# A change to a kernel

A Trainium2 kernel in raw Bass. Each change is traced through the code before it is run; then its result is given, and at the end why.

## The inputs

From the reference program:

~~~python
D_MODEL = 1024
BATCH = 1
SEQ = 1024
DEPTH = 1
DEC_BATCH = 8
DEC_SEQ = 8
PAST_LEN = 1024
PAGE_SIZE = 128
HEAD_DIM = 64
NSA_HEADS = 8
NSA_KV_HEADS = 2
NSA_GROUP = NSA_HEADS // NSA_KV_HEADS
NSA_W = NSA_HEADS * HEAD_DIM
NSA_KV_W = NSA_KV_HEADS * HEAD_DIM
CMP_LEN = 32
CMP_STRIDE = 16
CMP_HID = 128
SLC_BLOCK = 64
SLC_TOPK = 16
WINDOW = 512
RET_HEADS = 4
RET_W = RET_HEADS * HEAD_DIM
RET_CHUNK = 64
MEM_HEADS = 4
MEM_W = MEM_HEADS * HEAD_DIM
N_MEM = 256
MIX_W = NSA_W + RET_W + MEM_W
IN_SIZES = (NSA_W, 2 * NSA_KV_W, 2 * NSA_KV_W, 2 * NSA_KV_W, 3 * NSA_HEADS, NSA_W, RET_W, RET_W, RET_W, RET_W, MEM_W, MEM_W)
IN_W = 2 * NSA_W + 6 * NSA_KV_W + 3 * NSA_HEADS + 4 * RET_W + 2 * MEM_W
Q_BLOCK = 128
ROPE_BASE = 10000.0
EPS = 1e-6
NEG_INF = -1e30
SCALE = HEAD_DIM ** -0.5
kernel_name = 'hymba_nsa_retention_decoder_step'
_drawn_inputs = setup_inputs
def setup_inputs(seed: int = 0) -> dict:
    key = jax.random.key(seed)
    ks = jax.random.split(key, 24)
    f32 = jnp.float32
    nrm = lambda k, s, sc: jax.random.normal(k, s, f32) * sc
    n_pages = PAST_LEN // PAGE_SIZE
    n_used = DEC_BATCH * n_pages
    n_pool = n_used + n_used // 4
    wb = min(WINDOW, PAST_LEN)
    page_table = jax.random.permutation(ks[8], n_pool)[:n_used].reshape(DEC_BATCH, n_pages).astype(jnp.int32)
    return {
        'x_prompt': nrm(ks[0], (BATCH, SEQ, D_MODEL), 1.0),
        'mem_prompt': nrm(ks[1], (BATCH, N_MEM, D_MODEL), 1.0),
        'x_sample': nrm(ks[2], (DEC_BATCH, DEC_SEQ, D_MODEL), 1.0),
        'cache_nsa_cmp': nrm(ks[3], (DEPTH, n_pool, PAGE_SIZE, 2, NSA_KV_HEADS, HEAD_DIM), 1.0),
        'cache_nsa_slc': nrm(ks[4], (DEPTH, n_pool, PAGE_SIZE, 2, NSA_KV_HEADS, HEAD_DIM), 1.0),
        'cache_nsa_win': nrm(ks[5], (DEPTH, DEC_BATCH, wb, 2, NSA_KV_HEADS, HEAD_DIM), 1.0),
        'state_ret': nrm(ks[6], (DEPTH, DEC_BATCH, RET_HEADS, HEAD_DIM, HEAD_DIM), 1.0),
        'cache_mem': nrm(ks[7], (DEPTH, DEC_BATCH, N_MEM, 2, MEM_HEADS, HEAD_DIM), 1.0),
        'page_table': page_table,
        'ln_mix': 1.0 + nrm(ks[9], (DEPTH, D_MODEL), 0.05),
        'w_in': nrm(ks[10], (DEPTH, D_MODEL, IN_W), D_MODEL ** -0.5),
        'cmp_pe': nrm(ks[11], (DEPTH, 2, CMP_LEN, HEAD_DIM), 0.1),
        'cmp_w1': nrm(ks[12], (DEPTH, 2, CMP_LEN * HEAD_DIM, CMP_HID), (CMP_LEN * HEAD_DIM) ** -0.5),
        'cmp_b1': nrm(ks[13], (DEPTH, 2, CMP_HID), 0.02),
        'cmp_w2': nrm(ks[14], (DEPTH, 2, CMP_HID, HEAD_DIM), CMP_HID ** -0.5),
        'ret_gn': 1.0 + nrm(ks[15], (DEPTH, RET_W), 0.05),
        'ln_mem': 1.0 + nrm(ks[16], (DEPTH, D_MODEL), 0.05),
        'w_mem_kv': nrm(ks[17], (DEPTH, D_MODEL, 2 * MEM_W), D_MODEL ** -0.5),
        'w_out': nrm(ks[18], (DEPTH, MIX_W, D_MODEL), MIX_W ** -0.5),
        'ln_final': 1.0 + nrm(ks[19], (D_MODEL,), 0.05),
    }
def setup_inputs(seed=0):
    import zlib
    import numpy as np
    out = dict(_drawn_inputs(seed))
    spreads = {}
    factors = {'cache_nsa_cmp': 2.764,
     'cache_nsa_slc': 4.878,
     'cmp_pe': 5.637,
     'cmp_b1': 8.0,
     'ret_gn': 4.299,
     'cache_mem': 3.24}
    for name, (base, spread) in spreads.items():
        noise = np.random.default_rng([zlib.crc32(name.encode()), seed]).standard_normal(out[name].shape)
        drawn = base * np.exp(spread * noise) if base else spread * noise
        out[name] = jnp.asarray(drawn.astype(out[name].dtype))
    for name, factor in factors.items():
        out[name] = (out[name] * factor).astype(out[name].dtype)
    return out
~~~

## The kernel

This version passes the check below. Parts that the changes do not touch are left out, as marked.

~~~python
import numpy as np
import concourse.bass as bass
from concourse import mybir
F32 = mybir.dt.float32
F32R = mybir.dt.float32r
BF16 = mybir.dt.bfloat16
I32 = mybir.dt.int32
ALU = mybir.AluOpType
ACT = mybir.ActivationFunctionType
AX = mybir.AxisListType
D = 1024
T = 1024
NDB, DS = 8, 8
NS_TOK = NDB * DS
PAST, PAGE, NPOOL = 1024, 128, 80
NPG = PAST // PAGE
HD = 64
QT = T // 128
NT = QT + 1
NM = 256
WIN = 512
INW = 3352
KT = D // 128
SCALE = HD ** -0.5
EPS = 1e-6
# ... lines 26 to 32 stand in the diff
    return NS_TOK if n == QT else 128
def tile_col(n):
    return 128 * n if n <= QT else T + NS_TOK + 128 * (n - NT)
def constants():
# ... lines 37 to 46 left out
    rb, rs = r // 64, r % 8
    new = []
    for p in range(4):
        j = np.arange(64)
        new.append(np.where((j[None, :] // 8 == 2 * p + rb[:, None]) & (j[None, :] % 8 <= rs[:, None]), 0.0, NEG))
    winh = np.where(np.arange(8)[None, :] <= rs[:, None], NEG, 0.0)
    c["c_mask"] = np.concatenate([causal, tail] + cmpm + new + [winh], axis=1).astype(f)
    half = HD // 2
# ... lines 55 to 61 left out
    dd = np.concatenate([dq, dk], axis=1)
    c["c_rope"] = np.concatenate([(dd[:, :, None] * cs[:, None, :]).reshape(-1, 256), (dd[:, :, None] * sn[:, None, :]).reshape(-1, 256)], axis=1).astype(f)
    m_le_n = (q <= k).astype(f)
    same_b = (q // 8 == k // 8).astype(f)
    c["c_ret"] = np.concatenate([m_le_n, (m_le_n * same_b), (q // 64 == k // 64).astype(f)], axis=1).astype(f)
# ... lines 67 to 71 left out
    c["c_col"] = np.stack(dec + selkv + selh + selb + [rs], axis=1).astype(f)
    c["c_sum"] = ((r[:, None] // 32 == r[None, :] // 32) & (rs[:, None] == rs[None, :])).astype(f)
# ... lines 74 to 86 left out
class Link:
    def __init__(self, eng, sem):
        self.eng, self.sem, self.n = eng, sem, 0
    def do(self, ins):
        self.n += 1
        ins.then_inc(self.sem, 1)
    def wait(self):
        self.eng.wait_ge(self.sem, self.n)
    def step(self, ins):
        self.do(ins)
        self.wait()
def build(nc, io):
# ... lines 99 to 101 left out
    def S(name):
        if name not in sem:
            sem[name] = nc.alloc_semaphore(name)
        return sem[name]
    hD = nc.dram_tensor("h_scratch", [T + NS_TOK, INW], F32, kind="Internal").ap()
    oD = nc.dram_tensor("o_scratch", [NDB * 64, 3 * HD], F32, kind="Internal").ap()
# ... lines 108 to 117 left out
    new_mem = io["new_mem"][0, 0].rearrange("m a h d -> m (a h d)")
# ... lines 119 to 123 left out
    ident = fix("ident", [128, 128])
# ... lines 125 to 130 left out
    OC = fix("OC", [128, NT, 256])
    oc_end = fix.at
    small = fix("small", [128, 160])
# ... lines 134 to 137 left out
    HST = 4
# ... lines 139 to 184 left out
    rsq = rg("rsq", [128, 256])
# ... lines 186 to 191 left out
    gnb = rg("gnb", [128, 256])
# ... lines 193 to 208 left out
    P = [rp(f"P{i}", [128, T]) for i in range(2)]
# ... lines 210 to 231 left out
    VM = rp("VM", [128, 2, 256])
# ... lines 233 to 241 left out
    SG = ru("SG", [128, 2, NPG, 256])
    MK = nc.alloc_sbuf_tensor_at("s_MK", [128, 4, 2, 512], F32, offset=sg_at)
    wg_at = ru.at
    WG = ru("WG", [128, 2, 4, 256])
# ... lines 246 to 254 left out
    PC = ru("PC", [128, 64])
    pw_at = ru.at
    PW = ru("PW", [128, WIN + 64])
# ... lines 258 to 264 left out
    qs = rq("qs", [NS_TOK, 4, 2, HD])
# ... lines 266 to 271 left out
    OMs = ru("OMs", [128, 2, HD])
    OSp = [ru(f"OSp{i}", [128, 3, HD]) for i in range(2)]
# ... lines 274 to 280 left out
    on_s = ru("on_s", [NS_TOK, 8, 3, HD])
    om_s = ru("om_s", [NS_TOK, 4, HD])
# ... lines 283 to 302 left out
    UNITS = [(i, l) for i, g in BLOCKS for l in (range(4 * g, 4 * g + 4) if g < 4 else (16, 17))]
    NV = len(UNITS)
# ... lines 305 to 319 left out
    sm_before = [sum(per_unit(l) for _, l in UNITS[:v]) for v in range(NV)]
    D_ORDER = [QT] + sorted(range(QT), key=lambda i: of_tile[i][-1])
    NITEM = NDB // 2 + 1
# ... lines 323 to 331 stand in the diff
        return 128 * (t // 4), 256 * (t % 4)
    def trunk():
        jobs, steps, late = [], [], []
# ... lines 335 to 341 left out
        steps.extend([("x", 0), ("split_a", ("w", 0)), ("hl", 0), ("split_b", ("w", 0))])
        jobs.append((0, 0))
        late.append(0)
        steps.extend([("job_a", 0), ("x", 1), ("job_b", 0), ("ss", 0), ("hl", 1), ("ss", 1)])
        for n in range(2, NT + 2):
            steps.append(("x", n))
            steps.append(("hl", n))
            if n == 2:
                steps.extend([("split_a", ("w", 1)), ("split_b", ("w", 1))])
# ... lines 351 to 354 left out
            steps.extend([("rs", n - 2), ("ss", n)])
            if n == 6:
                steps.extend([("split_a", ("c", 0)), ("split_b", ("c", 0))])
# ... lines 358 to 369 left out
        steps.extend([("rs", NT), ("rs", NT + 1)])
# ... lines 371 to 384 left out
        groups += [[("r_fin", 0), ("r_s_out", 0), ("load_k", 0)], [], [], [], [], [("ktr", 0), ("ktr", 1)], [("ktr", 2), ("ktr", 3)], [("ktr", 4), ("maskb", 0)], [("qtr", 0), ("qtr", 1)], [("qtr", 2)]]
        fill = []
        for j in range(2, NCH):
            tiles = (NT, NT + 1) if j in MEM_CHUNKS else range(NT)
            for i, t in enumerate(tiles):
                if j + 1 < NCH and i == (0 if j in MEM_CHUNKS else 4):
                    steps.append(("split_a", ("w", j + 1)))
                if j + 1 < NCH and i == (1 if j in MEM_CHUNKS else 5):
# ... lines 393 to 396 left out
                if groups:
                    group = groups.pop(0)
                    steps.extend(group)
# ... lines 400 to 405 stand in the diff
    proj_jobs, b_steps = trunk()
    ring = [e for what, e in b_steps if what == "split_b"]
    ring_at = {e: 2 * k for k, e in enumerate(ring)}
    def by_act(j):
        return j in ACT_CHUNKS
    def evac_count(q, act):
        return sum(by_act(j) == act for j, _ in proj_jobs[:q + 1])
    def wait_evac(eng, q):
        act = by_act(proj_jobs[q][0])
        eng.wait_ge(S("h_evac_act") if act else S("h_evac_dve"), evac_count(q, act))
    last_job, first_job = {}, {}
    for q, (j, t) in enumerate(proj_jobs):
        last_job[j] = q
        first_job.setdefault(j, q)
    def wait_stored(eng, q):
        for i in range(HST):
            eng.wait_ge(S(f"h_out{i}"), 16 * len(range(i, q + 1, HST)))
# ... lines 423 to 445 left out
    def split_hi(act, e, halves):
        for half in halves:
            m = ring_at[e] + half
            act.wait_ge(S(f"w_in{half}"), 16 * (m // 2 + 1))
            if half == 0 and e[0] == "w" and e[1] >= 2:
                act.wait_ge(S("h_mm"), last_job[e[1] - 2] + 1)
# ... lines 452 to 454 left out
            if e[0] == "w":
                for k in range(4):
                    nc.scalar.activation(hi[:, k], raw[:, k], ACT.Copy, scale=split_gain(e, 4 * half + k)).then_inc(S("w_hi"), 1)
            else:
                nc.scalar.copy(hi, raw).then_inc(S("w_hi"), 1)
    def split_lo(dve, e, halves):
        for half in halves:
# ... lines 462 to 464 left out
            if e[0] == "w":
                for k in range(4):
                    dve.wait_ge(S("w_hi"), before + k + 1)
                    ins = nc.vector.scalar_tensor_tensor(out=lo[:, k], in0=raw[:, k], scalar=split_gain(e, 4 * half + k), in1=hi[:, k].bitcast(F32), op0=ALU.mult, op1=ALU.subtract)
# ... lines 469 to 485 left out
        ch, cl = tile_col(t) + (NS_TOK if t > QT else 0), tile_col(t) - (NS_TOK if t > QT else 0)
# ... lines 487 to 495 left out
    def x_split(n, g, dst):
        at = tile_col(n) + (NS_TOK if n > QT and dst is xhi or n == QT and dst is xlo else -NS_TOK if n > QT else 0)
        return (xhi if n == QT else dst)[:, 4 * g:4 * g + 4, at:at + tile_rows(n)]
    def sp_trunk(sp):
# ... lines 500 to 510 left out
        for what, n in b_steps:
# ... lines 512 to 521 left out
            elif what == "gather" and n == NDB // 2:
                sp.wait_ge(S("c_regroup"), 4 * n)
                wait_stored(sp, last_job[0])
                sp.dma_start(G[0:64].rearrange("c p a k d -> c p (a k d)"),
                             hD[0:T, C_KVC:C_KVC + 256].rearrange("(c p) n -> c p n", p=16)).then_inc(S("g_new"), 16)
            elif what == "load_rc":
                sp.wait_ge(S("c_regroup"), 2 * NIDX)
                sp.dma_start(retc[:], io["c_ret"]).then_inc(S("r_const"), 16)
                sp.dma_start(gnb[:], io["ret_gn"].to_broadcast([128, 256])).then_inc(S("r_const"), 16)
                wait_stored(sp, last_job[4])
# ... lines 532 to 546 left out
            elif what == "r_s_out":
                sp.wait_ge(S("r_ns"), 4)
                for i in range(4):
                    pr, par = i // 2, i % 2
                    q = slice(64 * par, 64 * par + 64)
                    sp.dma_start(io["new_ret_s"][0, :, 2 * pr + par].rearrange("b d e -> d b e"), BDs[q, :, pr, q]).then_inc(S("r_stout"), 16)
            elif what == "load_k":
# ... lines 554 to 560 stand in the diff
                sp.dma_start(mraw[:], io["c_mask"]).then_inc(S("p_m"), 16)
# ... lines 562 to 568 stand in the diff
            sp.wait_ge(S("r_rope"), n - 1)
        r = tile_rows(n)
        sp.dma_start(rr[n % 2][0:r], hD[128 * n:128 * n + r, C_QR:C_QR + 768]).then_inc(S(f"r_in{n % 2}"), 16)
        sp.dma_start(rt[n % 2][0:r], io["c_rope"][128 * n:128 * n + r, :]).then_inc(S(f"r_in{n % 2}"), 16)
    def load_q(sp, i):
# ... lines 574 to 579 left out
        for j in range(2):
            sp.dma_start(qd[par[i]][64 * j:64 * j + 64], qD[:, 128 * i:128 * i + 128].rearrange("(h d) t -> d h t", d=HD)).then_inc(S(f"p_q{par[i]}"), 16)
    def pool_trunk(pool):
        ch = Link(pool, S("r_pool"))
# ... lines 584 to 586 left out
        pool.dma_start(pD[:, :, 0:1], io["page_table"].rearrange("b (p o q) -> (b p) o q", o=1, q=1).to_broadcast([NDB * NPG, NPG, 1]), allow_slow_non_contiguous=True).then_inc(S("row_in"), 16)
# ... lines 588 to 593 left out
        ch.step(pool.tensor_tensor(rowf[:], rowf[:], colc[:, 18:19].to_broadcast([128, NDB // 2]), ALU.add))
        ch.step(pool.tensor_copy(rowi[1][:], rowf[:]))
        for what, n in b_steps:
            if what == "gather" and n < NDB // 2:
                if n >= 1:
                    pool.wait_ge(S("c_regroup"), 4 * n)
                pool.indirect_dma_start(G[:].rearrange("c p a k d -> c (p a k d)"), None,
                                        io["cache_nsa_cmp"][0].rearrange("o (c p) a k d -> (o c) (p a k d)", p=16),
                                        bass.IndirectOffsetOnAxis(ap=rowi[1][:, n:n + 1], axis=0)).then_inc(S("g_in"), 16)
# ... lines 603 to 612 left out
            elif what == "ev":
# ... lines 614 to 617 left out
                if turned(j, t):
                    at, tok = turned_parts(j, t)
                    at += 256 * Q_CHUNKS.index(j)
                    pool.dma_start(qD[at:at + 128, tok:tok + 256], hst[n % HST][:, 0:256]).then_inc(S(f"h_out{n % HST}"), 16)
                    continue
                dst = new_mem[128 * (t - NT):128 * (t - NT) + 128, c:c + w] if j in MEM_CHUNKS else hD[128 * t:128 * t + r, c:c + w]
                pool.dma_start(dst, hst[n % HST][0:r, 0:w]).then_inc(S(f"h_out{n % HST}"), 16)
# ... lines 625 to 656 left out
    def rope(pool, ch, n):
# ... lines 658 to 669 left out
        ch.wait()
        ch.do(pool.tensor_tensor(o[:, :, 0], rtmp[0:r, 0], rtmp[0:r, 1], ALU.subtract))
        pool.tensor_tensor(o[:, :, 1], rtmp[0:r, 2], rtmp[0:r, 3], ALU.add).then_inc(S("r_rope"), 1)
    def rstd(t):
        return small[0:tile_rows(t), 48 + t:49 + t]
    def pe_trunk(pe):
# ... lines 676 to 740 left out
        nc.tensor.transpose(bank(7, 2 * KT), graw[:], ident[0:2 * KT, 0:2 * KT]).then_inc(S("gain_tr"), 1)
        for what, n in b_steps:
            if what == "x":
# ... lines 744 to 747 left out
                for g in range(2):
# ... lines 749 to 751 left out
                    for k in range(4):
                        l = nc.tensor.transpose(bank(4 + i % 4)[:, 128 * k:128 * k + r], xraw[n % NX][0:r, 128 * (4 * g + k):128 * (4 * g + k) + 128], ident[0:r, 0:r])
                    l.then_inc(S("x_tr"), 1)
            elif what == "rrow":
                pe.wait_ge(S("x_rs"), QT)
                pe.wait_ge(S("c_lo"), 4 * NIDX)
                for t in range(QT):
                    l = nc.tensor.transpose(bank(4 + t // 4)[:, 128 * (t % 4):128 * (t % 4) + 128], rstd(t).to_broadcast([128, 128]), ident[:])
# ... lines 760 to 769 left out
            elif what == "pe":
                pe.wait_ge(S("c_const"), 64)
                pe.wait_ge(S("x_lo"), 2 * (NT + 2))
                nc.tensor.transpose(bank(7, 32), pe_raw[:], ident[0:32, 0:32]).then_inc(S("c_pe"), 1)
# ... lines 774 to 781 left out
            elif what == "r_o":
                r_output(pe, n)
            elif what == "r_o2":
                pe.wait_ge(S("r_ns"), 1)
# ... lines 786 to 791 stand in the diff
                    for pr in range(2):
                        for m in range(2):
                            l = nc.tensor.transpose(bank(4)[:, 256 * pr + 128 * m:256 * pr + 128 * m + 128], Kmt[:, m, 128 * pr:128 * pr + 128], ident[:])
                else:
                    for j in range(4):
                        l = nc.tensor.transpose(bank(4 + n)[:, 128 * j:128 * j + 128], Ktok[:, n // 2, 4 * (n % 2) + j, :], ident[:])
# ... lines 798 to 801 left out
    def ct_views(c, dst):
        r = irows(item(c // 4)[0])
        return (dst[c % 2][:, :, 0:2 * r].rearrange("p k (v c) -> p k v c", v=2),
                bank(4 + c % 2).rearrange("p (k v c) -> p k v c", k=2, v=2)[:, :, :, 0:r])
    def pe_views(c, dst):
        v, g = c // 4, c % 4
        return dst[c % 2][:, :, 256:258], pe_t[:, 16 * v:16 * v + 16].rearrange("p (l k) -> p k l", l=2)[:, 2 * g:2 * g + 2, :]
# ... lines 809 to 818 left out
    def act_trunk(act):
        act.dma_start(ident[:], io["c_ident"]).then_inc(S("ident_in"), 16)
# ... lines 821 to 829 left out
        for what, n in b_steps:
            if what == "ss":
# ... lines 832 to 835 left out
                nc.scalar.activation(xsq[0:r, :], xraw[n % NX][0:r, :], ACT.Square, accum_out=small[0:r, n:n + 1]).then_inc(S("x_ss"), 1)
            elif what == "rs":
                r = tile_rows(n)
                act.wait_ge(S("x_ms"), n + 1)
                nc.scalar.activation(small[0:r, 32 + n:33 + n], small[0:r, 16 + n:17 + n], ACT.Sqrt).then_inc(S("x_sd"), 1)
            elif what == "hl":
                hi(n)
            elif what == "rrow":
                act.wait_ge(S("c_kv"), kv_count(NIDX - 1))
                for g in range(2):
                    act.wait_ge(S("rrow_tr"), g + 1)
# ... lines 847 to 852 stand in the diff
                if t == QT:
                    act.wait_ge(S("h_fold"), sum(by_act(k) and u == QT for k, u in proj_jobs[:n + 1]))
                    src = dst[:, 0:w_n[j]]
                else:
                    act.wait_ge(S("h_mm"), n + 1)
# ... lines 858 to 864 stand in the diff
                    nc.scalar.activation(dst[:, 0:256], src, ACT.Silu, scale=rstd(t)).then_inc(S("h_evac_act"), 1)
            elif what == "tr":
                if n >= 2:
                    act.wait_ge(S("c_mm"), n - 1)
                if n < 8:
# ... lines 870 to 872 left out
                    dst, src = pe_views(n, cthi)
                    nc.scalar.copy(dst, src).then_inc(S("c_peh"), 1)
                act.wait_ge(S("c_tr"), n + 1)
                dst, src = ct_views(n, cthi)
                nc.scalar.copy(dst, src).then_inc(S("c_hi"), 1)
            elif what == "gelu":
# ... lines 879 to 886 left out
                nc.scalar.activation(hid[n % 2][:, 0:m, 0:63], bank(6, 64 * m).rearrange("p (g c) -> p g c", c=64)[:, :, 0:63],
                                     ACT.Gelu_apprx_tanh, bias=small[:, 64 + v:65 + v]).then_inc(S("c_gelu"), 1)
# ... lines 889 to 901 left out
            elif what == "r_fin":
                act.wait_ge(S("r_ve"), 1)
                nc.scalar.activation(small[:, 116:152], small[:, 80:116], ACT.Sqrt).then_inc(S("r_sd"), 1)
            elif what == "qtr":
# ... lines 906 to 908 left out
            elif what == "ktr":
                act.wait_ge(S("p_ktr"), n + 1)
                for kv in range(2):
                    hv, _, src = k_views(n, kv)
                    nc.scalar.copy(hv, src).then_inc(S("p_khi"), 1)
    def dve_trunk(dve):
        ch = Link(dve, S("x_dve"))
# ... lines 916 to 936 left out
        for what, n in b_steps:
            if what == "ss":
                r = tile_rows(n)
                dve.wait_ge(S("x_ss"), n + 1)
                nc.vector.tensor_scalar(small[0:r, 16 + n:17 + n], small[0:r, n:n + 1], 1.0 / D, EPS, ALU.mult, ALU.add).then_inc(S("x_ms"), 1)
                if n == 1:
                    dve.wait_ge(S("const_in"), 16)
                    dve.wait_ge(S("ident_in"), 16)
                    nc.vector.tensor_copy(identb[:], ident[:]).then_inc(S("identb"), 1)
            elif what == "rs":
                r = tile_rows(n)
                dve.wait_ge(S("x_sd"), n + 1)
                ch.step(nc.vector.reciprocal(small[0:r, 48 + n:49 + n], small[0:r, 32 + n:33 + n]))
                rsqrt_polish(dve, ch, small[0:r, 48 + n:49 + n], small[0:r, 16 + n:17 + n], small[0:r, 64 + n:65 + n])
                nc.vector.tensor_copy(small[0:r, 64 + n:65 + n], small[0:r, 48 + n:49 + n]).then_inc(S("x_rs"), 1)
# ... lines 952 to 955 left out
            elif what == "ev" and proj_jobs[n][1] == QT:
# ... lines 957 to 960 left out
                dst, at = hst[n % HST][0:NS_TOK, 0:w_n[j]], 512 * (n % 4)
                ch.step(nc.vector.tensor_copy(dst, psum[NS_TOK:2 * NS_TOK, at:at + w_n[j]]))
                if by_act(j):
                    nc.vector.tensor_tensor(dst, dst, job_out(n), ALU.add).then_inc(S("h_fold"), 1)
                else:
                    ch.step(nc.vector.tensor_tensor(dst, dst, job_out(n), ALU.add))
                    nc.vector.tensor_scalar(dst, dst, rstd(QT), None, ALU.mult).then_inc(S("h_evac_dve"), 1)
            elif what == "ev" and not by_act(proj_jobs[n][0]):
# ... lines 969 to 972 left out
                dst = hst[n % HST][0:tile_rows(t), 0:w_n[j]]
                if turned(j, t):
                    _, tok = turned_parts(j, t)
                    dve.wait_ge(S("rrow"), 2)
                    nc.vector.tensor_tensor(dst, job_out(n), rrow[:, tok:tok + 256], ALU.mult).then_inc(S("h_evac_dve"), 1)
                else:
                    nc.vector.tensor_scalar(dst, job_out(n), rstd(t), None, ALU.mult).then_inc(S("h_evac_dve"), 1)
            elif what == "tr":
                dve.wait_ge(S("c_hi"), n + 1)
                if n < 8:
                    dst, src = pe_views(n, ctlo)
                    hv, _ = pe_views(n, cthi)
                    nc.vector.tensor_tensor(dst, src, hv.bitcast(F32), ALU.subtract).then_inc(S("c_pel"), 1)
                dst, src = ct_views(n, ctlo)
                hv, _ = ct_views(n, cthi)
                nc.vector.tensor_tensor(dst, src, hv.bitcast(F32), ALU.subtract).then_inc(S("c_lo"), 1)
# ... lines 989 to 991 left out
            elif what == "gelu":
                u, v = item(n)
                if u == 0:
                    dve.wait_ge(S("c_mm"), 4 * n + 4)
                    nc.vector.tensor_tensor(small[:, 64 + v:65 + v], psum[:, 512 * 6 + 256:512 * 6 + 257], b1[:, v:v + 1], ALU.add).then_inc(S("c_bias"), 1)
# ... lines 997 to 1009 left out
                rv.finish()
            elif what == "ktr":
                for kv in range(2):
# ... lines 1013 to 1019 stand in the diff
            elif what == "maskb":
                dve.wait_ge(S("p_m"), 16)
                nc.vector.tensor_copy(maskb[:], mraw[:]).then_inc(S("p_maskb"), 1)
    KV_BANKS = (5, 6, 4, 5)
    def r_transposes(pe, n):
# ... lines 1025 to 1032 left out
        for i in range(4):
            l = nc.tensor.transpose(bank(4)[:, 128 * i:128 * i + r], ro[n % 2][0:r, 128 * i:128 * i + 128], ident[0:r, 0:r])
# ... lines 1035 to 1082 left out
    class retention_dve:
        def __init__(self, dve):
            self.dve, self.ch = dve, Link(dve, S("r_dve"))
        def start(self):
            dve = self.dve
            self.ch.step(nc.vector.memset(small[:, 80:116], 1.0))
# ... lines 1089 to 1103 left out
        def norm(self, n):
# ... lines 1105 to 1108 left out
            oc = OC[0:r, n].rearrange("p (h e) -> p h e", h=4)
            mu, var = small[0:r, 152:156], small[0:r, 80 + 4 * n:84 + 4 * n]
            ch.step(nc.vector.tensor_reduce(out=mu, in_=o, op=ALU.add, axis=AX.X))
            ch.step(nc.vector.tensor_scalar(mu, mu, 1.0 / HD, None, ALU.mult))
# ... lines 1113 to 1119 stand in the diff
            if n < QT:
                for pr in range(2):
                    o = 512 * 4 + 128 * pr
# ... lines 1123 to 1125 left out
                ch.step(nc.vector.tensor_tensor(kvt[:, 0:2], kvt[:, 0:2], BD[:], ALU.add))
# ... lines 1127 to 1129 left out
            else:
                for g in banks:
# ... lines 1132 to 1134 left out
                    for i in range(4):
                        ch.do(nc.vector.tensor_tensor(kvt[:, i], psum[:, o + 128 * i:o + 128 * i + 128], bdm, ALU.mult))
                    ch.wait()
                    ch.step(nc.vector.tensor_tensor(kvt[:], kvt[:], BDs[:, 2 * g:2 * g + 2].rearrange("p b r e -> p (b r) e"), ALU.add))
                    for pr in range(2):
                        l = nc.vector.tensor_scalar(BDs[:, 2 * g:2 * g + 2, pr], kvt[:].rearrange("p (b r) e -> p b r e", b=2)[:, :, pr], colc[:, 2 + pr:3 + pr], None, ALU.mult)
                    l.then_inc(S("r_ns"), 1)
                    dve.wait_ge(S("r_ns"), g + 1)
        def finish(self):
            dve, ch = self.dve, self.ch
            v, sd, rs = small[:, 80:116], small[:, 116:152], small[:, 116:152]
            nc.vector.tensor_scalar(v, v, 1.0 / HD, EPS, ALU.mult, ALU.add).then_inc(S("r_ve"), 1)
            dve.wait_ge(S("r_sd"), 1)
            ch.step(nc.vector.reciprocal(rs, sd))
            rsqrt_polish(dve, ch, rs, v, small[:, 0:36])
# ... lines 1150 to 1157 stand in the diff
        ch.step(nc.vector.tensor_scalar(tmp, tmp, -0.5, 1.5, ALU.mult, ALU.add))
        last = nc.vector.tensor_tensor(y, y, tmp, ALU.mult)
        if done is None:
# ... lines 1161 to 1171 left out
    def softmaxes(v):
        i, l = UNITS[v]
        base, at = 1024 * ((v + 1) % 2), sm_before[v]
        if l >= 16:
            m = l - 16
            return [(at + j, 24 + 2 * m + j, 3, 2 * m + j, 0, NM, [(base + 512 * j, NM)], 256 * j) for j in range(2)]
        g, j = l // 4, l % 2
        h, k0 = g + 4 * j, 0 if l % 4 < 2 else max(0, i - WIN // 128)
        n = 128 * (i + 1 - k0)
        halves = [(base, n)] if n <= 512 else [(base, n // 2), (base + 512, n // 2)]
        if l % 4 < 2:
            return [(at, 6 * g + j, 0, h, 0, n, halves, 0)]
        if k0 == 0:
            halves = [(base + NC, n)] if n + NC <= 512 else [(base + NC, n // 2), (base + 512 + NC, n // 2)]
            c_at = base
        else:
            c_at = base + 512 + (n // 2 if i == QT - 1 else 448)
        return [(at, 6 * g + 2 + j, 1, h, k0, n, halves, 0), (at + 1, 6 * g + 4 + j, 2, h, 0, 64, [(c_at, NC)], 640)]
    def score_parts(v):
        i, l = UNITS[v]
        if l < 16 and l % 4 >= 2:
            (_, _, _, h, k0, n, halves, _), (_, _, _, _, _, _, ((c_at, _),), _) = softmaxes(v)
# ... lines 1194 to 1205 left out
        for _, _, b, h, _, _, views, _ in softmaxes(v):
# ... lines 1207 to 1211 left out
    def tiles_of(v):
        return [(a, k, 128) for a, s in enumerate(softmaxes(v)) for k in range((s[5] + 127) // 128)]
# ... lines 1214 to 1229 left out
    def schedule():
        chunks, steps, waiting, outs = [], [], [], []
        act_of, turn, ranks = [], [0], {}
        def add(c):
# ... lines 1234 to 1353 left out
    for what, n in p_steps:
# ... lines 1355 to 1364 left out
    def sm_count(v):
        return softmaxes(v)[-1][0] + 1
# ... lines 1367 to 1376 left out
    def y_out(n, jj):
        t = D_ORDER[n]
        dst = io["y_prompt"][0, 128 * t:128 * t + 128, :] if t < QT else io["y_sample"].rearrange("b s d -> (b s) d")
        return dst if jj is None else dst[:, 512 * jj:512 * jj + 512]
    def sp_attend(sp):
# ... lines 1382 to 1399 left out
        sp.dma_start(kvn[0:NS_TOK], srows[:, C_KVS:C_KVS + 512]).then_inc(S("s_const"), 16)
        sp.dma_start(csum[:], io["c_sum"]).then_inc(S("s_const"), 16)
        sp.dma_start(cblk[:], io["c_blk"]).then_inc(S("s_const"), 16)
# ... lines 1403 to 1408 stand in the diff
        for what, n in p_steps:
            if what == "load_q":
                load_q(sp, n)
# ... lines 1412 to 1419 left out
            elif what == "load_fin":
                sp.wait_ge(S("o_out"), 16 * (NPAIR + 2))
                for b in range(NDB):
                    sp.dma_start(on_s[DS * b:DS * b + DS], oD[64 * b:64 * b + 64, :].rearrange("(h s) (r d) -> s h r d", s=DS, d=HD)).then_inc(S("on_in"), 16)
# ... lines 1424 to 1430 left out
            elif what == "load_m":
                t = D_ORDER[n]
                if n == 0:
                    sp.wait_ge(S("p_qs"), 3 * (QT - 1))
                    sp.wait_ge(S("s_mxo"), 16)
                    sp.dma_start(gf[:], io["ln_final"].rearrange("(o n) -> o n", o=1).to_broadcast([128, D])).then_inc(S("d_const"), 16)
# ... lines 1437 to 1440 left out
            elif what == "load_x":
                t = D_ORDER[n]
                if n == 0:
                    sp.wait_ge(S("p_qk"), NV)
# ... lines 1445 to 1459 left out
    def pe_attend(pe, finish):
# ... lines 1461 to 1467 left out
        def qk(v):
# ... lines 1469 to 1480 left out
            for _, _, b, h, k0, n, views, _ in softmaxes(v):
# ... lines 1482 to 1504 left out
        def transposes(c):
# ... lines 1506 to 1529 left out
            elif kind[0] == "sq":
# ... lines 1531 to 1535 left out
                for pr in range(2):
                    l = nc.tensor.transpose(o[:, 384 + 64 * pr:448 + 64 * pr], qms[:, 128 * pr:128 * pr + 128], ident[0:64, 0:64])
            elif kind[0] == "mk":
                b = kind[1]
                pe.wait_ge(S(f"m_in{b // 4}"), 64)
                for pr in range(2):
                    for m in range(2):
                        l = nc.tensor.transpose(o[:, 256 * pr + 128 * m:256 * pr + 128 * m + 128], MKs[b // 4][:, b % 4, m, 128 * pr:128 * pr + 128], ident[:])
# ... lines 1544 to 1550 left out
            elif kind[0] == "mt":
                g = kind[1]
                pe.wait_ge(S("m_exp"), g + 1)
                for m in range(2):
                    l = nc.tensor.transpose(o[:, 128 * m:128 * m + 128], PM[:, 128 * m:128 * m + 128], ident[:])
# ... lines 1556 to 1561 left out
            elif kind[0] == "kt":
# ... lines 1563 to 1567 left out
                for j in range(4):
                    src = SG[:, k // 2, 4 * (k % 2) + j, 0:128] if k < 4 else WG[:, k - 4, j, 0:128]
                    l = nc.tensor.transpose(o[:, 128 * j:128 * j + 128], src, ident[:])
# ... lines 1571 to 1590 left out
            elif kind[0] == "st":
                _, p, part = kind
                pe.wait_ge(S("s_exp"), 3 * p + (2 if part == 2 else 3))
                for j, (k, w) in enumerate(S_CHUNKS[part]):
                    l = nc.tensor.transpose(o[0:w, 128 * j:128 * j + 128], s_prob(k, w), ident[:])
            else:
# ... lines 1597 to 1608 left out
                for k in range(4):
                    for b, rows in pair:
                        nc.tensor.matmul(o[rows, 256:384], PTS[:, 8 + k, rows], WG[:, b, k, 128:256], start=k == 0, stop=False, skip_group_check=True)
# ... lines 1612 to 1622 stand in the diff
            else:
                sides = [[(p, k, w) for p, (_, k, w) in enumerate(p_chunks[pair[0]][2])]] * 2
            for m in range(len(sides[0])):
                for j in range(2):
# ... lines 1627 to 1629 left out
                    _, num, b, h, k0, keys = softmaxes(vj)[a][0:6]
# ... lines 1631 to 1634 left out
                    kv = HD * (h // 4)
                    val = VM[:, k, HD * h:HD * h + HD] if b == 3 else VC[0:w, NDB, kv:kv + HD] if b == 2 else V[:, b, k0 + k, kv:kv + HD]
# ... lines 1637 to 1658 left out
        for what, n in p_steps:
# ... lines 1660 to 1680 left out
    def sample_copy(eng, copy, c, sem):
        kind, src = p_chunks[c], bank(4 + c % 3)
        eng.wait_ge(S("p_tr"), c + 1)
        if kind[0] == "mk":
            copy(KTm[:, kind[1] % 4], src.rearrange("p (r m) -> p r m", r=2)).then_inc(sem, 1)
        elif kind[0] == "mt":
            copy(PTM[:], src[:, 0:256].rearrange("p (j c) -> p j c", j=2)).then_inc(sem, 1)
        elif kind[0] == "kt":
            k = kind[2]
            copy(KTs[:, k // 2, 512 * (k % 2):512 * (k % 2) + 512] if k < 4 else KTw[:, k - 4, :], src).then_inc(sem, 1)
        elif kind[0] == "sw":
            copy(PW[:, 0:WIN], src).then_inc(sem, 1)
        else:
            part = S_CHUNKS[kind[2]]
            w, n = part[0][1], len(part)
            copy(PTS[0:w, part[0][0]:part[0][0] + n, :], src[0:w, 0:128 * n].rearrange("p (j c) -> p j c", j=n)).then_inc(sem, 1)
# ... lines 1697 to 1706 left out
    kv_copies = [(io["new_cmp_p"][0, 0].rearrange("t a k d -> t (a k d)"), kv_rows(C_KVC)),
                 (io["new_slc_p"][0, 0].rearrange("t a k d -> t (a k d)"), kv_rows(C_KVS)),
                 (io["new_win_p"][0, 0].rearrange("t a k d -> t (a k d)"), kv_rows(C_KVW)[T - WIN:T]),
                 (io["new_cmp_s"][0].rearrange("b t a k d -> (b t) (a k d)"), kv_new(C_KVC)),
# ... lines 1711 to 1717 stand in the diff
            dst = (PC[:, 0:63], PW[:], PSl[:])[j]
            nc.scalar.activation(dst, dst, ACT.Exp, bias=snb[:, 4 + j:5 + j], scale=SCALE, accum_out=ssm[:, 4 + j:5 + j]).then_inc(S("s_exp"), 1)
        for what, n in p_steps:
            if what == "sm":
# ... lines 1722 to 1729 left out
                for s in softmaxes(v):
                    g = s[0]
                    dst = P[v % 2][:, s[7]:s[7] + s[5]]
                    if len(s[6]) == 2:
                        dst = dst.rearrange("p (a b) -> p a b", a=2)
                    nc.scalar.activation(dst, s_view(s), ACT.Exp, bias=nb[:, g % NNB:g % NNB + 1],
                                         accum_out=ssum[:, par[i], s[1]:s[1] + 1]).then_inc(S("p_exp"), 1)
            elif what == "t":
                kind = p_chunks[n]
                if kind[0] == "x":
                    act.wait_ge(S("p_tr"), n + 1)
                    if kind[1] < 2:
                        act.wait_ge(S("p_qk"), NV)
# ... lines 1743 to 1763 left out
            elif what == "me":
                act.wait_ge(S("m_nb"), n + 1)
                nc.scalar.activation(PM[:], PM[:], ACT.Exp, bias=snb[:, n:n + 1], scale=SCALE, accum_out=ssm[:, n:n + 1]).then_inc(S("m_exp"), 1)
# ... lines 1767 to 1776 left out
            elif what == "y":
                r = tile_rows(D_ORDER[n])
                for jj in range(2):
# ... lines 1780 to 1782 left out
                    nc.scalar.activation(y_half(yo, n, jj), y_half(yt, n, jj), ACT.Square, accum_out=small[0:r, n + 80 * jj:n + 80 * jj + 1]).then_inc(S("d_ss"), 1)
                act.wait_ge(S("d_ms"), n + 1)
                nc.scalar.activation(small[0:r, 32 + n:33 + n], small[0:r, 16 + n:17 + n], ACT.Sqrt).then_inc(S("d_sd"), 1)
                if n == NT - 1:
                    act.wait_ge(S("d_y"), 2 * n + 1)
                    act.wait_ge(S("y_rs"), 1)
                    nc.scalar.activation(y_half(yo, n, 0), y_half(yo, n, 0), ACT.Copy, scale=small[0:r, 48 + n:49 + n]).then_inc(S("y_fin"), 1)
                    act.wait_ge(S("y_fin"), 1)
                    act.dma_start(y_out(n, 0), y_half(yo, n, 0)).then_inc(S("y_last"), 16)
    def dve_attend(dve):
        ch = Link(dve, S("p_dve"))
# ... lines 1794 to 1811 left out
        def normalize(c):
# ... lines 1813 to 1820 left out
            nc.vector.tensor_tensor(Oi[n % 2][:, 0:n_g, :], bank(4 + c % 3, n_g * HD).rearrange("p (u d) -> p u d", d=HD),
                                    w.rearrange("p (u o) -> p u o", o=1).to_broadcast([128, n_g, HD]), ALU.mult).then_inc(S("pt_dve"), 1)
# ... lines 1823 to 1826 left out
        def sample_chunk(c):
# ... lines 1828 to 1836 left out
            elif kind[0] == "mv":
# ... lines 1838 to 1844 left out
                nc.vector.scalar_tensor_tensor(out=t, in0=oh[:, 3], scalar=colc[:, 9:10], in1=t, op0=ALU.mult, op1=ALU.add).then_inc(S("pt_dve"), 1)
                wait_chunk_read(dve, c)
                nc.vector.tensor_scalar(t, t, ssm[:, 2 + g:3 + g], None, ALU.mult).then_inc(S("m_o"), 1)
            elif kind[0] == "sc":
# ... lines 1849 to 1852 left out
                ch.wait()
# ... lines 1854 to 1861 left out
            elif kind[0] == "ss":
                a = kind[2]
                nc.vector.tensor_tensor(PSl[:, 512 * a:512 * a + 512].rearrange("p (n c) -> p n c", c=64), o.rearrange("p (n c) -> p n c", c=64),
                                        sel[:, 8 * a:8 * a + 8].rearrange("p (n o) -> p n o", o=1).to_broadcast([128, 8, 64]), ALU.add).then_inc(S("pt_dve"), 1)
            else:
# ... lines 1867 to 1875 left out
                nc.vector.scalar_tensor_tensor(out=t[:], in0=oh[:, :, 1], scalar=colc[:, 5:6], in1=t[:], op0=ALU.mult, op1=ALU.add).then_inc(S("pt_dve"), 1)
                wait_chunk_read(dve, c)
                nc.vector.tensor_tensor(t[:], t[:], rs3[:].rearrange("p (r o) -> p r o", o=1).to_broadcast([128, 3, HD]), ALU.mult).then_inc(S("s_o"), 1)
        for what, n in p_steps:
# ... lines 1880 to 1922 left out
            elif what == "y":
# ... lines 1924 to 1927 left out
                for jj in range(2):
# ... lines 1929 to 1935 left out
                    nc.vector.tensor_tensor(y_half(yt, n, jj), psum[0:r, o:o + 512], x, ALU.add).then_inc(S("d_sum"), 1)
# ... lines 1937 to 1941 left out
                nc.vector.scalar_tensor_tensor(out=v, in0=small[0:r, 80 + n:81 + n], scalar=1.0 / D, in1=v0, op0=ALU.mult, op1=ALU.add).then_inc(S("d_ms"), 1)
# ... lines 1943 to 1968 left out
        on = o[:].rearrange("p (b j) d -> p b (j d)", b=3)
# ... lines 1970 to 1983 left out
        ch = Link(pool, S("p_pool"))
# ... lines 1985 to 2011 left out
        for what, n in p_steps:
# ... lines 2013 to 2089 left out
def kernel(**inputs):
# ... lines 2091 to 2094 left out
    for name, a in {**inputs, **constants()}.items():
        a = np.ascontiguousarray(a)
        arrays[f"in_{name}"] = a
        io[name] = nc.dram_tensor(f"in_{name}", a.shape, mybir.dt.from_np(a.dtype), kind="ExternalInput").ap()
    for name, shape in _OUTS:
        io[name] = nc.dram_tensor(f"out_{name}", shape, F32, kind="ExternalOutput").ap()
# ... lines 2101 to 2103 left out
~~~

## The check

Each version is built for the chip and then run in the instruction-level simulator with its race detector on. The run must end, and the outputs must be finite and agree with the reference within bounds. A version can fail by a data race, a semaphore race, a deadlock, NaN or inf, wrong values, a read of memory that it has not written, or a refusal by the build. The simulator fills memory that was never written with NaN and refuses most reads of bytes that still belong to an earlier tile.

## Change 1, to the kernel above

~~~diff
--- before.py
+++ after.py
@@ -26,7 +26,7 @@
 NEG = -1e30
 C_QN, C_KVC, C_KVS, C_KVW, C_G, C_ZN, C_QR, C_ZR, C_QM, C_ZM = 0, 512, 768, 1024, 1280, 1304, 1816, 2584, 2840, 3096
 CHUNKS = [(0, 512, 256), (0, 768, 256), (0, 1816, 256), (0, 2072, 256), (0, 2328, 256), (0, 1024, 280), (1, 0, 256), (0, 1304, 256),
-          (1, 256, 256), (0, 256, 256), (0, 2840, 256), (0, 0, 256), (0, 1560, 256), (0, 2584, 256), (0, 3096, 256)]
+          (0, 256, 256), (0, 2840, 256), (0, 0, 256), (0, 1560, 256), (0, 2584, 256), (0, 3096, 256), (1, 256, 256)]
 NCH = len(CHUNKS)
 LOG_G = np.log1p(-np.exp2(-5.0 - np.arange(4)))
 def tile_rows(n):
@@ -323,9 +323,9 @@
     NIDX = 2 * NITEM
     item = lambda idx: (idx // 2, idx % 2)
     irows = lambda u: 128 if u < NDB // 2 else 64
-    ACT_CHUNKS = (5, 7, 12, 13, 14)
-    MEM_CHUNKS = (6, 8)
-    Q_CHUNKS = (11, 9, 10)
+    ACT_CHUNKS = (5, 7, 11, 12, 13, 14)
+    MEM_CHUNKS = (6, 14)
+    Q_CHUNKS = (10, 8, 9)
     def turned(j, t):
         return j in Q_CHUNKS and t < QT
     def turned_parts(j, t):
@@ -400,6 +400,7 @@
                     fill += [(len(jobs) + 1, e) for what, e in group if what == "split_b"]
                 while fill and fill[0][0] <= len(jobs):
                     steps.append(("load_w", fill.pop(0)[1]))
+        steps.extend([("table", 0), ("qlo", 0), ("qlo", 1), ("qlo", 2)])
         evict(0)
         assert not groups, len(groups)
         return jobs, steps
@@ -554,7 +555,7 @@
                 sp.wait_ge(S("r_done"), NT)
                 sp.wait_ge(S("r_use"), NT)
                 sp.wait_ge(S("r_stout"), 16 * 6)
-                wait_stored(sp, last_job[11])
+                wait_stored(sp, last_job[10])
                 for br, c in enumerate((C_KVS, C_KVW)):
                     sp.dma_start(Ktok[:, br], hD[0:T, c:c + 128].rearrange("(t p) n -> p t n", p=128)).then_inc(S(f"p_k{br}"), 16)
                 sp.dma_start(Kmt[:], new_mem[:, 0:256].rearrange("(t p) n -> p t n", p=128)).then_inc(S("p_k2"), 16)
@@ -562,7 +563,6 @@
                 load_q(sp, FIRST)
                 for br, c in enumerate((C_KVS, C_KVW)):
                     sp.dma_start(V[:, br], hD[0:T, c + 128:c + 256].rearrange("(t p) n -> p t n", p=128)).then_inc(S("p_v"), 16)
-                sp.dma_start(VM[:], new_mem[:, 256:512].rearrange("(t p) n -> p t n", p=128)).then_inc(S("p_v"), 16)
     def load_r(sp, n):
         if n >= 2:
             sp.wait_ge(S("r_use"), n - 1)
@@ -786,6 +786,7 @@
                 r_states((6, 7)).then_inc(S("r_use"), 1)
             elif what == "ktr":
                 pe.wait_ge(S(f"p_k{n // 2}"), 16)
+                pe.wait_ge(S("r_ns"), 4)
                 pe.wait_ge(S("r_done"), NT)
                 if n == 4:
                     pe.wait_ge(S("p_klo"), 2)
@@ -847,6 +848,9 @@
                     nc.scalar.activation(rrow[:, 512 * g:512 * g + 512], bank(4 + g), ACT.Copy, scale=SCALE).then_inc(S("rrow"), 1)
             elif what in ("split_a", "split_b"):
                 split_hi(act, n, (int(what == "split_b"),))
+            elif what == "table":
+                act.wait_ge(S("r_done"), 2 * NT)
+                nc.scalar.activation(small[:, 152:153], ident[:, 0:1], ACT.Exp).then_inc(S("p_table"), 1)
             elif what == "ev" and by_act(proj_jobs[n][0]):
                 j, t = proj_jobs[n]
                 src, dst = job_out(n), hst[n % HST][0:tile_rows(t)]
@@ -858,7 +862,9 @@
                     if n >= HST:
                         act.wait_ge(S(f"h_out{n % HST}"), 16 * (n // HST))
                 act.wait_ge(S("x_rs"), NT + 2)
-                if j == 5:
+                if j == NCH - 1:
+                    nc.scalar.activation(dst[:, 0:256], src, ACT.Copy, scale=rstd(t)).then_inc(S("h_evac_act"), 1)
+                elif j == 5:
                     nc.scalar.activation(dst[:, 0:256], src[:, 0:256], ACT.Copy, scale=rstd(t)).then_inc(S("h_part"), 1)
                     nc.scalar.activation(dst[:, 256:280], src[:, 256:280], ACT.Sigmoid, scale=rstd(t)).then_inc(S("h_evac_act"), 1)
                 else:
@@ -1013,7 +1019,7 @@
                     dve.wait_ge(S("p_khi"), 2 * n + kv + 1)
                     hv, lv, src = k_views(n, kv)
                     nc.vector.tensor_tensor(lv, src, hv.bitcast(F32), ALU.subtract).then_inc(S("p_klo"), 1)
-            elif what == "qtr":
+            elif what == "qlo":
                 dve.wait_ge(S("q0_hi"), n + 1)
                 dve.wait_ge(S("h_mm"), last_job[NCH - 2] + 1)
                 nc.vector.tensor_tensor(QB[0][:, 4 * n:4 * n + 4, :], qd[0][:, 4 * n:4 * n + 4, :], QA[0][:, 4 * n:4 * n + 4, :].bitcast(F32), ALU.subtract).then_inc(S("q0_lo"), 1)
@@ -1113,7 +1119,9 @@
             nc.vector.tensor_tensor(oc, o, mu.rearrange("p (h o) -> p h o", o=1).to_broadcast([r, 4, HD]), ALU.subtract).then_inc(S("r_o"), 1)
             dve.wait_ge(S("r_o"), n + 1)
             ch.step(nc.vector.tensor_tensor(rsq[0:r], OC[0:r, n], OC[0:r, n], ALU.mult))
-            ch.step(nc.vector.tensor_reduce(out=var, in_=rsq[0:r].rearrange("p (h e) -> p h e", h=4), op=ALU.add, axis=AX.X))
+            ch.do(nc.vector.tensor_reduce(out=var, in_=rsq[0:r].rearrange("p (h e) -> p h e", h=4), op=ALU.add, axis=AX.X))
+            nc.vector.tensor_tensor(OC[0:r, n], OC[0:r, n], gnb[0:r], ALU.mult).then_inc(S("r_done"), 1)
+            ch.wait()
         def state(self, n, banks):
             dve, ch, bdm = self.dve, self.ch, retc[:, 256:384]
             dve.wait_ge(S("r_use"), n + 1) if n < QT else dve.wait_ge(S("r_kvs"), 1)
@@ -1150,8 +1158,8 @@
             for n in range(NT):
                 r = tile_rows(n)
                 oc = OC[0:r, n].rearrange("p (h e) -> p h e", h=4)
-                ch.step(nc.vector.tensor_tensor(oc, oc, rs[0:r, 4 * n:4 * n + 4].rearrange("p (h o) -> p h o", o=1).to_broadcast([r, 4, HD]), ALU.mult))
-                nc.vector.tensor_tensor(OC[0:r, n], OC[0:r, n], gnb[0:r], ALU.mult).then_inc(S("r_done"), 1)
+                dve.wait_ge(S("r_done"), NT)
+                nc.vector.tensor_tensor(oc, oc, rs[0:r, 4 * n:4 * n + 4].rearrange("p (h o) -> p h o", o=1).to_broadcast([r, 4, HD]), ALU.mult).then_inc(S("r_done"), 1)
     def rsqrt_polish(dve, ch, y, v, tmp, done=None):
         ch.step(nc.vector.tensor_tensor(tmp, y, y, ALU.mult))
         ch.step(nc.vector.tensor_tensor(tmp, tmp, v, ALU.mult))
@@ -1403,6 +1411,7 @@
         sp.dma_start(pt[:], io["page_table"].rearrange("b p -> (b p)").rearrange("(a n) -> a n", a=1)).then_inc(S("s_const"), 16)
         load_mem(0)
         load_mem(1)
+        sp.dma_start(VM[:], new_mem[:, 256:512].rearrange("(t p) n -> p t n", p=128)).then_inc(S("p_k2"), 16)
         for o, c, w in ((0, C_ZN, 512), (512, C_ZR, 256), (768, C_ZM, 256)):
             sp.dma_start(zs[:, o:o + w], srows[:, c:c + w]).then_inc(S("s_z"), 16)
         sp.dma_start(gs[:], srows[:, C_G:C_G + 24]).then_inc(S("s_z"), 16)
@@ -1612,11 +1621,14 @@
                 for b, rows in pair:
                     l = nc.tensor.matmul(o[rows, 256:384], PTS[:, T_NEWW, rows], kvn[:, 384:512], start=False, stop=True, skip_group_check=True)
             l.then_inc(S("p_tr"), 1)
+        first_mem = min(v for v in range(NV) if any(s[2] == 3 for s in softmaxes(v)))
         def pv(pair):
             v = p_chunks[pair[0]][1]
             i, l = UNITS[v]
             if pair[0] == p_index[0]:
-                pe.wait_ge(S("p_v"), 48)
+                pe.wait_ge(S("p_v"), 32)
+            if v == first_mem:
+                pe.wait_ge(S("p_k2"), 32)
             wait_chunks_read(pe, pair)
             if l >= 16:
                 sides = [[(p, k, 128) for p, (a, k, _) in enumerate(p_chunks[pair[0]][2]) if a == j] for j in range(2)]
@@ -1711,7 +1723,6 @@
                  (io["new_slc_s"][0].rearrange("b t a k d -> (b t) (a k d)"), kv_new(C_KVS)),
                  (io["new_win_s"][0, :, WIN - DS:WIN].rearrange("b t a k d -> b t (a k d)"), kv_new(C_KVW).rearrange("(b t) n -> b t n", b=NDB))]
     def act_attend(act):
-        nc.scalar.activation(small[:, 152:153], ident[:, 0:1], ACT.Exp).then_inc(S("p_table"), 1)
         act.wait_ge(S("h_mm"), len(proj_jobs))
         def sample_exp(p, j):
             act.wait_ge(S("s_nb"), 3 * p + j + 1)
~~~

### Trace

1. The hunks in order.
- CHUNKS: (1,256,256), the memory V projection, moves from index 8 to index 14; old 9..14 become 8..13.
- ACT_CHUNKS gains 11, MEM_CHUNKS becomes (6, 14), Q_CHUNKS becomes (10, 8, 9).
- `trunk()` appends ("table",0) and three ("qlo",n) before `evict(0)`.
- `load_k` waits for `last_job[10]` and no longer loads VM.
- PE `ktr` gains `r_ns >= 4`.
- ACT gains `table`: Exp into small[:,152:153] after `r_done >= 2*NT`.
- ACT `ev` gains a Copy branch for j == 14.
- DVE q0_lo work moves from "qtr" to "qlo".
- `norm` multiplies OC by gnb and increments r_done; `finish` multiplies only by rs.
- VM is loaded in `sp_attend` on p_k2.
- `pv` waits p_v 32, and p_k2 32 at `first_mem`.
- The early Exp leaves `act_attend`.

2. Do the renumbered tuples still name the same columns? New list: 8=(0,256), 9=(0,2840), 10=(0,0), 11=(0,1560), 12=(0,2584), 13=(0,3096), 14=(1,256). Old Q_CHUNKS (11,9,10) were columns 0, 256, 2840; new (10,8,9) are the same in the same order, so `256 * Q_CHUNKS.index(j)` keeps the qD rows. The old ACT set was 1024, 1304, 1560, 2584, 3096; the new 5, 7, 11, 12, 13 is that set, plus 14. The numbering agrees.

3. Job order. Old jobs through chunk 11 held two memory chunks; new jobs through chunk 10 hold one, with the same nine-tile chunks. `last_job[10]` is two jobs earlier than old `last_job[11]`, and the total is unchanged. Could `load_k` hang SP ahead of weight loads it must issue? It waits for fewer jobs than before. Most of the groups are built in the left-out lines 371 to 384. Weight 14 is split at tiles 4 and 5 of chunk 13, and `split_hi` waits `last_job[12] + 1`.

4. The new ACT branch. For j = 14, t is 9 or 10, never QT, so the `h_mm >= n + 1` branch is taken. The h_out reuse wait stands above. `rstd(t)` is small[:,57:59]. Does the late use find it overwritten? `finish` uses 80:152 and tmp 0:36; norm's mu is 152:156; the GELU bias is near 64. None of these touches 57 or 58. The pool stores to `new_mem[.., c:c+w]` because 14 is in MEM_CHUNKS, with c = 256. Evacuation counts go through `by_act`, so they follow.

5. Retention norm. `rsq` from OC is stepped, `var` is issued with `do`, then OC *= gnb increments r_done. The reduce reads rsq and writes small, the multiply touches OC and gnb, so they need no order between them; `ch.wait()` closes the reduce. The OC subtraction was waited by `r_o >= n + 1`. Is gnb landed by the first norm? Its DMA shares r_const with retc; the wait stands in left-out lines. A wait for retc on that shared semaphore that was not the full count would already be ambiguous, so a full-count wait is the likely form, but this stays unprinted. Algebra: (o-mu)*gnb*rs equals the old product.

6. `finish`: first trip waits `r_done >= 9`, exactly the nine norms, so the OC writes have landed before oc *= rs. Later trips pass at once on other tiles' OC. The total is 18. DVE issues all these increments in order.

7. Now `r_done >= NT` means less to the others. SP `load_k` may overwrite retention buffers while `finish` runs. `finish` reads small and OC, which are `fix` memory, and no longer reads gnb. rsq and gnb are last read in norm 8: the multiply is itself the ninth increment, and the reduce on rsq precedes it on the strict FIFO queue. Is rsq covered? The final state work follows `ch.wait()` and leads to r_ns 4; `r_s_out` waits for that on SP before `load_k`. That also covers kvt and BDs, with r_stout 96.

8. PE `ktr` overwrites banks 4 to 7. Norm reads end with r_done 9, while the sample-state reads of PSUM may come afterwards. The added `r_ns >= 4` closes those: each group's last scalar op follows its PSUM reads, which `ch.wait()` fences.

9. Who now orders OC consumers after `finish`? Old PE `ktr` carried that transitively through its wait `r_done >= NT`; that wait no longer does. ACT `table` waits `r_done >= 18`, and all attention Exps come after it on ACT. A consumer that mixes normalized attention with OC depends on those Exps. The explicit consumer waits are in left-out lines; even one written for NT would be covered along that path. small[:,152] cannot meet mu writes, since all norms precede 18.

10. Can `table` hang? ACT needs DVE `finish`, which needs ACT's Sqrt from `r_fin`, an earlier step. DVE's remaining work before it does not need the ACT evictions behind `table`, since `finish` comes in an earlier step. The remaining evictions may be Silu or Copy, and a table load is placed per function.

11. `qlo`: waits q0_hi n+1 from ACT `qtr`, already earlier, and `h_mm >= last_job[13] + 1`. If the fold of (13, QT) sits in `evict(0)`, behind `qlo`, does PE need that fold first? Its matmul writes its own bank of four, and among the projection jobs only those four later need it back; no such jobs exist. Does QB[0] overlap operands of chunk 14, still running? Chunk 14 formerly read tiles 0..8 under the same wait and now reads memory columns. The QB address is left out; memory columns lie interleaved across KT slices, so a buffer placed over only them is improbable. This is a residual risk, also for other buffers freed after chunk 8.

12. VM load. It reads columns 256:512 of new_mem, stored by the last two jobs. Which line waits? The printed neighbours pt, load_mem(0), load_mem(1), zs have no direct wait between them, yet zs read C_ZM, formerly chunk 14, the last stored. So the wait for the last chunk's stores must lie before zs, in the left-out opening or inside load_mem; VM stands just before zs with no gap. If it names `last_job[NCH - 1]` or the job count, it covers VM.

13. p_k2 now has two DMAs, and the DMA page of the Trainium skill warns that two in flight on one semaphore can satisfy a wait early. PE `ktr` 4 waits `p_k2 >= 16`. VM is issued only after the last job's store, which needs the last job's matmul, which follows `ktr` 4 on PE. So Kmt's 16 have all arrived before VM starts. `p_k2 >= 32` then means VM landed.

14. `p_v`: two V loads give 32, and the wait is 32. `first_mem` is the smallest unit with kind 3, and its `pv` waits before reading VM; later memory units follow on PE if chunks are in unit order. SP reaches VM before its `p_steps` loop, so no circular wait shows.

15. Weighing. No printed line yields a fault. The riskiest new access is the VM read of new_mem after the last chunk's store, closed by the store wait that zs already required; the p_k2 reuse is closed by PE order of `ktr` 4 before the last jobs. Residual risks are aliasing with memory columns and the unprinted OC waits. The forecast is a pass.

Verdict before the run: it passes the check (chance of passing: 79 in 100).

### Result

The version passed the check. It also gave the right result on a Trainium2 chip.

## Why change 1 passed

A near version failed with a data race:

~~~text
RaceCondition: Single-core race (core 0)
READ(p_VM_142) without proper synchronization with prior op WRITE(p_VM_142) that updates p_k2 to 32, but this READ only waited on p_k2 >= 16. The prior op is SDMA packets on HWDGE queue of SP (qSPDynamicHW) engines 0,1,2,3,4,5,6,7,8,9,10,11,12,13,14,15 (#106 on engine 0).
Prior Instruction I-401 :  SP DMACopy out=[dt.float32@p_VM_142_set:[[512, 128], [256, 2], [1, 256]]] in=[dt.float32@out_new_mem_set+256:[[512, 128], [65536, 2], [1, 256]]] queue=qSPDynamicHW mode=Copy oob_is_err=True cce_op=AluOpType.bypass single_packet=False ant_dge_precooked=True  update:S[p_k2]+=16
[cut]
~~~

From that version to this one:

~~~diff
--- before.py
+++ after.py
@@ -1629,5 +1629,5 @@
                 pe.wait_ge(S("p_v"), 32)
             if v == first_mem:
-                pe.wait_ge(S("p_k2"), 16)
+                pe.wait_ge(S("p_k2"), 32)
             wait_chunks_read(pe, pair)
             if l >= 16:
~~~

The most exposed access is the PE's read of VM. The memory V projection `(1, 256, 256)` now runs last, so the VM load moved from the p_v group to `sp_attend` and counts on p_k2. That semaphore already holds 16 from the Kmt load, which PE `ktr` 4 awaits with `pe.wait_ge(S(f"p_k{n // 2}"), 16)`. VM's completion takes it to 32. Only `pe.wait_ge(S("p_k2"), 32)` at `v == first_mem` therefore orders the read after the load.

The near version waited for 16 there, a value Kmt alone meets. Its message says so: the write by I-401 "updates p_k2 to 32, but this READ only waited on p_k2 >= 16". The rule comes from the message, and the DMA skill page agrees: only the full increment shows that the data landed. The lowered `p_v` wait of 32 matches the two V loads left.

Two DMAs sharing one semaphore is safe when they are not in flight together. `ktr` 4 on PE precedes the last matmul jobs. VM likely starts only after their stores, though that store wait is left out. In the retention part, the nine norms and nine `finish` products give `r_done` 18, and `r_ns >= 4` guards the banks that `ktr` reuses.

The trace in hindsight. The forecast was right. Steps 13 and 14 decided it: 16 for Kmt plus 16 for VM makes 32, and the wait stands before the first memory unit's read. One side remark is false: step 10 says that a table load is placed per function, while the ScalarE page of the Trainium skill says that tables are loaded as named sets, so functions of one set need no switch; the step's finding that `table` cannot hang does not rest on it. Steps 3, 5, 7, 9, 11, 12 and 14 rested partly on left-out lines: the groups, the gnb wait, the order of norm 8 and the last state work, the OC consumers, QB's address, the store wait before VM and the unit order. Step 13 also needs step 12's store wait. The pass settles those doubts for the simulator, and the chip gave the right result, but neither shows the unseen lines.

To carry over. When a load is moved onto a semaphore that an earlier load already raised, check that its reader waits for the sum of both increments, and, where a wait takes the earlier load's count alone (here `p_k2 >= 16`), that the earlier load has fully landed before the later one is issued.
